# A change to a kernel

A Trainium2 kernel in raw Bass. Each change is traced through the code before it is run; then its result is given, and at the end why.

## The inputs

From the reference program:

~~~python
D_MODEL = 1024
BATCH = 1
SEQ = 512
DEPTH = 2
GRID_W = 64
CTX_LEN = 256
N_MIXERS = 2
N_MLA_LAYERS = (DEPTH + 1) // 2
N_CONV_LAYERS = DEPTH // 2
MLA_HEADS = 8
QK_NOPE = 128
QK_ROPE = 64
QK_DIM = QK_NOPE + QK_ROPE
V_DIM = 128
Q_LORA = 384
KV_LORA = 256
ROPE_FREQS = QK_ROPE // 4
ROPE_THETA = 10000.0
ATTN_SCALE = QK_DIM ** -0.5
Q_BLOCK = 128
CONV_WIDTH = 3
N_EXPERTS = 16
EC_CAPACITY = 2
D_EXPERT = 1024
EPS = 1e-6
ADA_INIT = 0.5
kernel_name = "hybrid_mla_shortconv_ecmoe_dit"
_drawn_inputs = setup_inputs
def setup_inputs(seed: int = 0) -> dict:
    key = jax.random.key(seed)
    ks = jax.random.split(key, 24)
    def nrm(k, shape, scale):
        return jax.random.normal(k, shape, jnp.float32) * scale
    return {
        "x": nrm(ks[0], (BATCH, SEQ, D_MODEL), 1.0),
        "c": nrm(ks[1], (BATCH, D_MODEL), 1.0),
        "ctx": nrm(ks[2], (BATCH, CTX_LEN, D_MODEL), 1.0),
        "c_ctx": nrm(ks[3], (D_MODEL,), 1.0),
        "norm_mix": 1.0 + nrm(ks[4], (DEPTH, D_MODEL), 0.1),
        "norm_ffn": 1.0 + nrm(ks[5], (DEPTH, D_MODEL), 0.1),
        "ada_w": nrm(ks[6], (DEPTH, D_MODEL, 6 * D_MODEL), ADA_INIT * D_MODEL ** -0.5),
        "ada_b": nrm(ks[7], (DEPTH, 6 * D_MODEL), 0.01),
        "mla_w_in": nrm(ks[8], (N_MLA_LAYERS, D_MODEL, Q_LORA + KV_LORA + QK_ROPE), D_MODEL ** -0.5),
        "mla_q_norm": 1.0 + nrm(ks[9], (N_MLA_LAYERS, Q_LORA), 0.1),
        "mla_w_qb": nrm(ks[10], (N_MLA_LAYERS, Q_LORA, MLA_HEADS * QK_DIM), Q_LORA ** -0.5),
        "mla_kv_norm": 1.0 + nrm(ks[11], (N_MLA_LAYERS, KV_LORA), 0.1),
        "mla_w_kvb": nrm(ks[12], (N_MLA_LAYERS, KV_LORA, MLA_HEADS * (QK_NOPE + V_DIM)), KV_LORA ** -0.5),
        "mla_q_gain": 1.0 + nrm(ks[13], (N_MLA_LAYERS, QK_DIM), 0.1),
        "mla_k_gain": 1.0 + nrm(ks[14], (N_MLA_LAYERS, QK_DIM), 0.1),
        "mla_w_out": nrm(ks[15], (N_MLA_LAYERS, MLA_HEADS * V_DIM, D_MODEL), (MLA_HEADS * V_DIM) ** -0.5),
        "conv_w_in": nrm(ks[16], (N_CONV_LAYERS, D_MODEL, 3 * D_MODEL), D_MODEL ** -0.5),
        "conv_w": nrm(ks[17], (N_CONV_LAYERS, CONV_WIDTH, D_MODEL), CONV_WIDTH ** -0.5),
        "conv_w_out": nrm(ks[18], (N_CONV_LAYERS, D_MODEL, D_MODEL), D_MODEL ** -0.5),
        "router_w": nrm(ks[19], (DEPTH, D_MODEL, N_EXPERTS), D_MODEL ** -0.5),
        "exp_w_gate": nrm(ks[20], (DEPTH, N_EXPERTS, D_MODEL, D_EXPERT), D_MODEL ** -0.5),
        "exp_w_up": nrm(ks[21], (DEPTH, N_EXPERTS, D_MODEL, D_EXPERT), D_MODEL ** -0.5),
        "exp_w_down": nrm(ks[22], (DEPTH, N_EXPERTS, D_EXPERT, D_MODEL), D_EXPERT ** -0.5),
    }
def setup_inputs(seed=0):
    import zlib
    import numpy as np
    out = dict(_drawn_inputs(seed))
    spreads = {}
    factors = {'ctx': 4.267,
     'ada_b': 3.113,
     'mla_q_norm': 8.0,
     'mla_kv_norm': 5.673,
     'mla_q_gain': 8.0,
     'mla_k_gain': 8.0,
     'norm_ffn': 4.217}
    for name, (base, spread) in spreads.items():
        noise = np.random.default_rng([zlib.crc32(name.encode()), seed]).standard_normal(out[name].shape)
        drawn = base * np.exp(spread * noise) if base else spread * noise
        out[name] = __import__('jax').numpy.asarray(drawn.astype(out[name].dtype))
    for name, factor in factors.items():
        out[name] = (out[name] * factor).astype(out[name].dtype)
    return out
~~~

## The kernel

This version passes the check below. Parts that the changes do not touch are left out, as marked.

~~~python
from contextlib import ExitStack
import numpy as np
import concourse.bass as bass
from concourse import mybir
F32 = mybir.dt.float32
U32 = mybir.dt.uint32
ALU = mybir.AluOpType
ACT = mybir.ActivationFunctionType
AX = mybir.AxisListType
P = 128
BANK = 512
GRID_W = 64
ROPE_THETA = 10000.0
EPS = 1e-6
EC_CAPACITY = 2
class Chain:
    def __init__(self, eng, sem):
        self.eng, self.sem, self.n = eng, sem, 0
    def link(self, ins):
        self.n = self.n + 1
        ins.then_inc(self.sem, 1)
        self.eng.wait_ge(self.sem, self.n)
# ... lines 23 to 25 left out
def build(nc, x, c, ctx, c_ctx, norm_mix, norm_ffn, ada_w, ada_b, mla_w_in, mla_q_norm, mla_w_qb,
          mla_kv_norm, mla_w_kvb, mla_q_gain, mla_k_gain, mla_w_out, conv_w_in, conv_w, conv_w_out,
          router_w, exp_w_gate, exp_w_up, exp_w_down, ident_in, rope_in, tok_in, out):
    _, T, D = x.shape
    CX = ctx.shape[1]
    KEYS = CX + T
    KC = D // P
    XT, CT = T // P, CX // P
# ... lines 34 to 40 left out
    HEADS = mla_w_qb.shape[2] // QK
    PAIRS = HEADS // 2
    LAT = mla_w_in.shape[2]
    VD = mla_w_kvb.shape[2] // HEADS - NOPE
    E, FF = exp_w_gate.shape[1], exp_w_gate.shape[3]
    CAP = EC_CAPACITY * T // E
    SCALE = float(QK) ** -0.5
    HALF = D // 2
    SCR = KEYS // 2
    GROUP = 4 * BANK
    FIRST_TILES = [(0, 1), (1, 1), (2, 2), (4, 2), (6, 2)]
    FIRST_LOADS = len(FIRST_TILES)
    GROUPS = [((0, 0), (0, 1)), ((0, 2), (0, 3)), ((0, 4), (1, 4)), ((1, 0), (1, 1)), ((1, 2), (1, 3))]
# ... lines 54 to 56 left out
    with es:
        def sb(name, cols, dt=F32, rows=P):
            return es.enter_context(nc.sbuf_tensor(name, [rows, cols], dt))[:, :]
        def sem(name):
            return es.enter_context(nc.semaphore(name))
        R = [sb(f"ring{n}", KC * FF) for n in range(3)]
        W = sb("work", 24576)
        small = sb("small", 3072)
        PS = es.enter_context(nc.psum_tensor("ps", [P, 8, BANK], F32))
        def view(t, lo, *dims):
            n = int(np.prod(dims))
            v = t[:, lo:lo + n]
            if len(dims) == 2:
                v = v.rearrange("p (a b) -> p a b", b=dims[1])
            if len(dims) == 3:
                v = v.rearrange("p (a b c) -> p a b c", b=dims[1], c=dims[2])
# ... lines 73 to 85 stand in the diff
        modv = [[view(sb(f"mod{L}{n}", 2 * KC * 2), 0, 2, KC, 2) for n in "mf"] for L in range(2)]
        scl = [[view(sb(f"scl{L}{n}", KC * 2), 0, KC, 2) for n in "mf"] for L in range(2)]
        gate_mix, gate_ffn = sb("gate_mix", D), sb("gate_ffn", HALF)
# ... lines 89 to 106 stand in the diff
        lg_const, lg = sb("lg_const", E), sb("lg", E)
        xn_dram = nc.dram_tensor("xn_rows", (T, D), F32, kind="Internal").ap()
# ... lines 109 to 150 left out
        slot_rows = [view(t, lo, 4, FF) for t, lo in SLOT_AT]
        slot_cols = [view(t, lo, KC, HALF) for t, lo in SLOT_AT]
# ... lines 153 to 159 stand in the diff
        def slot_of(L, n):
# ... lines 161 to 171 left out
        def last_use(sl):
# ... lines 173 to 178 stand in the diff
        zT = view(W, 16384, KC, T)
        c_sb = view(W, 20480, 2, T)
# ... lines 181 to 196 left out
        def halves_of(u):
# ... lines 198 to 200 left out
            lo, hi = slice(0, KC // 2), slice(KC // 2, KC)
# ... lines 202 to 212 left out
        w_out = [mla_out, [slot_cols[sl] for sl in OUT_SLOT]]
# ... lines 214 to 220 stand in the diff
        rows_in_s = [sem("ctx_in"), sem("x_in0"), sem("x_in1")]
        win_in, wq_in, wkv_in = [sem(f"win_in{n}") for n in range(3)], sem("wq_in"), sem("wkv_in")
        mixw_in = [sem("mla_out_in")]
# ... lines 224 to 232 left out
        gate_in, gate_added, gate_mm = [sem("gate_in0"), sem("gate_in1")], sem("gate_added"), sem("gate_mm")
        unit_in = [sem("unit_in0"), sem("unit_in1")]
        ada_main, ada_rows, ada_sum, ada_out, mod_ready = (sem(n) for n in (
# ... lines 236 to 243 left out
        dve_step, act_step, pool_step = sem("dve_step"), sem("act_step"), sem("pool_step")
        conv_mm, p1_copied, joined = (sem(n) for n in ("conv_mm", "p1_copied", "joined"))
        h_summed, w_summed, z_ready, x_final = (sem(n) for n in ("h_summed", "w_summed", "z_ready", "x_final"))
# ... lines 247 to 258 stand in the diff
            "used", "half_used", "xs_in0_", "xs_in1_", "xs_T", "xs_mod",
# ... lines 260 to 262 left out
        WIN_CUTS = (0, 2, 4, KC)
# ... lines 264 to 284 left out
        def quarter(rows, q):
            lo = (q // 4) * HALF + q % 4
            return rows[:, lo:lo + HALF - 3:4]
        def nth(t, h):
# ... lines 289 to 294 stand in the diff
        block = es.enter_context(nc.Block())
        @block.sync
        def _(sp):
# ... lines 298 to 315 left out
            def load_first(u):
                k0, nk = FIRST_TILES[u]
                for kind in range(2):
                    lo = kind * D + k0 * P
# ... lines 320 to 356 left out
            for h in range(2):
                sp.dma_start(rope_gain[:, h, :], (mla_q_gain, mla_k_gain)[h][:, NOPE:QK].to_broadcast([P, ROPE])).then_inc(misc_in, 16)
                for m in range(2):
                    sp.dma_start(rope_cs[:, m, :, :].rearrange("p (t h) f -> p t h f", h=2)[:, :, h, :],
                                  rope_in[m].rearrange("(t p) f -> p t f", p=P)).then_inc(misc_in, 16)
            load_mix_bias(0)
            load_ffn_bias(0)
# ... lines 364 to 369 stand in the diff
                             ).then_inc(gate_in[h], 16)
            for n in range(UNITS):
# ... lines 372 to 390 left out
                for kk in range(2):
                    rows, buf = slice((2 * kp + kk) * P, (2 * kp + kk + 1) * P), ada_buf[n % 2][:, kk, :]
# ... lines 393 to 397 left out
            def load_chunk(L, n):
# ... lines 399 to 401 left out
                if n in SPLIT:
                    step = 4 // PIECES[n]
                    for piece in range(PIECES[n] - 1):
                        lo = piece * step
# ... lines 406 to 411 left out
            def load_ring(L):
                for n in RING[SLOTS:]:
                    if L == 0 and place_before(n) == ASIDE + 1:
                        sp.wait_ge(used[0], ASIDE + 1)
                        load_mix_bias(1)
# ... lines 417 to 438 stand in the diff
            for h, done in ((0, mixw_in[0]), (1, out_half_in)):
# ... lines 440 to 443 left out
            sp.dma_start(acc, x[0].rearrange("(t p) d -> p t d", p=P)).then_inc(xres_in, 16)
# ... lines 445 to 461 stand in the diff
                sl = CONV_SLOT[m, h]
                sp.dma_start(slot_cols[sl], conv_w_in[0, :, m * D + h * HALF:m * D + (h + 1) * HALF].rearrange("(k p) n -> p k n", p=P)
# ... lines 464 to 485 left out
            sp.wait_ge(z_ready, 2 * KC // 2)
# ... lines 487 to 502 stand in the diff
                sp.wait_ge(added[1], XT * (E - 1) + t + 1)
                sp.dma_start(out_rows[t * P:(t + 1) * P, :], acc[:, t, :]).then_inc(out_stored, 16)
            sp.wait_ge(out_stored, 16 * XT)
        @block.tensor
        def _(pe):
            mm, tr = nc.tensor.matmul, nc.tensor.transpose
# ... lines 509 to 522 left out
            def first_T(u):
                rows = 64 * FIRST_TILES[u][1]
# ... lines 525 to 531 left out
            def slices_sum(c, acc_w, bank):
                pe.wait_ge(slice_added, c * KC)
                for g in range(4):
# ... lines 535 to 556 stand in the diff
            tr(PS[:, 7, 0:2 * KC], cond_rows[0:2 * KC, :], ident[0:2 * KC, 0:2 * KC]).then_inc(setup_T, 1)
# ... lines 558 to 844 left out
            def mixer_out(L):
# ... lines 846 to 865 left out
                def rows(t, h):
                    pe.wait_ge(x_new[L], nth(t, h))
                    if t >= 1:
                        pe.wait_ge((xT_a, xT_d)[h][L], t)
                    elif L == 0:
                        pe.wait_ge(pT_a, 8 * PAIRS)
                        pe.wait_ge(pT_d, XT * PAIRS)
                    for q in range(4):
                        last = tr(PS[:, 4 + h, q * P:(q + 1) * P], quarter(acc[:, t, :], 4 * h + q), ident)
                    last.then_inc(xT_ps, 1)
                def logits(t, h):
                    pe.wait_ge((xT_a, xT_d)[h][L], t + 1)
                    if h == 0:
                        pe.wait_ge(cst_ok, 3 * L + 3)
                        if 1 <= t < XT - 1:
                            pe.wait_ge(lg_neg, XT * L + t)
                    for q in range(4):
                        k = 4 * h + q
                        last = mm(parts_at(t)[32 * q:32 * q + 32, :], router_w2[L][:, k * E:(k + 2) * E], xT[:, k * P:(k + 1) * P],
                                  start=h == 0, stop=h == 1)
                    if h == 1:
                        last.then_inc(part_ps[L], 1)
                def fold_logits(t):
                    pe.wait_ge(part_ok, XT * L + t + 1)
                    if t >= 1:
                        pe.wait_ge(lg_neg, XT * L + t)
                    mm(PS[:, 6, 2 * P:2 * P + E], lg_part, fold, start=True, stop=True).then_inc(lg_done, 1)
                def constant():
                    for q in range(4):
                        for h in range(2):
                            k = 4 * h + q
                            last = mm(PS[32 * q:32 * q + 32, 6, 3 * P:3 * P + 1], router_w2[L][:, k * E:(k + 2) * E],
                                      modv[L][1][:, 0, k, 0:1], start=h == 0, stop=h == 1)
                    last.then_inc(cst_ps, 1)
# ... lines 900 to 913 stand in the diff
# ... lines 914 to 950 left out
                logits(2, 1)
# ... lines 952 to 993 stand in the diff
                                if m == 0:
                                    pe.wait_ge(aside_in, 16 * 5 * (L + 1))
                            elif m == 0 and n in SPLIT:
                                pe.wait_ge(half_in[SPLIT.index(n)], 16 * (PIECES[n] - 1) * (L + 1))
                            elif m == 0 or n in SPLIT and m == 4 - 4 // PIECES[n]:
                                pe.wait_ge(slot_in[sl], 16 * loads_of(L, n))
                            for h in range(2):
                                last = mm(PS[64 * h:64 * h + 64, bank, :], lhsT[:, m * P + 64 * j:m * P + 64 * j + 64],
                                          aside[m][h] if n == ASIDE else slot_rows[sl][:, m, h * BANK:(h + 1) * BANK],
                                          start=j == 0 and m == 0, stop=j == 1 and m == 3)
                            if n in FREED and m < 3 and (m + 1) % (4 // FREED[n]) == 0:
                                last.then_inc(half_used[L], 1)
                        last.then_inc(used[L], 1)
# ... lines 1007 to 1012 left out
                def spread_first(e, r):
# ... lines 1014 to 1018 left out
# ... lines 1019 to 1037 stand in the diff
                        pe.wait_ge(hidT_ok[L], e)
                    pe.wait_ge(hid_ok[L], e + 1)
                    for q in range(4):
                        last = tr(PS[:, 3, q * P:(q + 1) * P], quarter(hid, q), ident)
# ... lines 1042 to 1051 stand in the diff
                    pe.wait_ge(added[L], XT * (E - 1) + max(t - 1, 0))
# ... lines 1053 to 1064 left out
            def conv_product(u, q):
# ... lines 1066 to 1068 left out
                lo, hi, t0, t1 = slice(0, KC // 2), slice(KC // 2, KC), slice(0, T // 2), slice(T // 2, T)
# ... lines 1070 to 1124 left out
        def _(act):
# ... lines 1126 to 1141 left out
            def first_rows(u):
                rows = 64 * FIRST_TILES[u][1]
                act.wait_ge(ada_main, u + 1)
                f(ada_part[0][0:rows, (u % 4) * P:(u % 4 + 1) * P], PS[0:rows, 6, 0:P], ACT.Copy).then_inc(ada_rows, 1)
# ... lines 1146 to 1281 left out
            def router_part(L):
# ... lines 1283 to 1317 left out
                    deviation(t + 1)
# ... lines 1319 to 1324 stand in the diff
                        act.wait_ge(hid_T[L], e)
                    f(hid, PS[:, 0, :], ACT.Silu).then_inc(silu_ok, 1)
# ... lines 1327 to 1351 left out
        def _(dve):
# ... lines 1353 to 1410 left out
            def take_gate_rows(c):
                dve.wait_ge(misc_in, 16 * 12)
                for half in range(2):
                    row = gate_mix[:, half * BANK:(half + 1) * BANK]
                    v.tensor_tensor(row, PS[:, GATE_BANKS[c][half], :], row, ALU.add).then_inc(gate_rows, 1)
# ... lines 1416 to 1459 left out
            def add_slice(k):
# ... lines 1461 to 1463 left out
                else:
                    dve.wait_ge(slice_added, k)
                    ins = v.scalar_tensor_tensor(out=ada_acc, in0=ada_slice[k % 3], scalar=cond_T[:, k, 0:1], in1=ada_acc,
# ... lines 1467 to 1537 left out
            def add_gate(L, k):
# ... lines 1539 to 1543 left out
                else:
                    dve.wait_ge(gate_added, KC * L + k)
                    ins = v.scalar_tensor_tensor(out=gate_mix if L == 1 and k == KC - 1 else rows, in0=rows, scalar=cond_T[:, k, 0:1],
# ... lines 1547 to 1551 left out
            def add_unit(n):
# ... lines 1553 to 1558 left out
                else:
                    dve.wait_ge(unit_added, n)
                    ins = v.tensor_tensor(sums, PS[:, UNIT_BANK[n], :], sums, ALU.add)
# ... lines 1562 to 1694 left out
            for n in range(2):
# ... lines 1696 to 1707 stand in the diff
                    dve.wait_ge(mo_done[L], nth(t, h))
# ... lines 1709 to 1722 left out
                def gates(t):
                    dve.wait_ge(lg_done, XT * L + t + 1)
                    dve.wait_ge(r_ok, XT * L + t + 1)
                    own.link(v.scalar_tensor_tensor(out=lg, in0=PS[:, 6, 2 * P:2 * P + E], scalar=stat[:, 8 + t:9 + t], in1=lg_const,
                                                    op0=ALU.mult, op1=ALU.add))
                    v.tensor_reduce(stat[:, 16:17], lg, AX.X, ALU.min).then_inc(lg_neg, 1)
# ... lines 1729 to 1752 stand in the diff
# ... lines 1753 to 1762 left out
# ... lines 1763 to 1831 stand in the diff
                def pick_rows(e):
                    if e == 0:
                        dve.wait_ge(tok_ok, 16 * 2 * (L + 1))
                    else:
                        dve.wait_ge(spread[L], 2 * e)
                    v.tensor_scalar(pick, tok_ids, row_f[:, e:e + 1], None, ALU.is_equal).then_inc(pick_ok, 1)
                def add_rows(e, r):
                    dve.wait_ge(spread[L], 2 * e + r + 1)
                    for t in (2 * r, 2 * r + 1):
# ... lines 1841 to 1847 stand in the diff
                    dve.wait_ge(silu_ok, E * L + e + 1)
                    dve.wait_ge(used[L], 6 * e + 4)
# ... lines 1850 to 1865 stand in the diff
                b = 4 + 2 * (t % 2)
                v.tensor_tensor(row, PS[:, b:b + 2, :], row, ALU.add).then_inc(added[L], 1)
# ... lines 1868 to 1981 left out
        def _(pool):
            g = nc.gpsimd
            own = Chain(pool, pool_step)
# ... lines 1985 to 2001 left out
            def experts(L):
# ... lines 2003 to 2017 stand in the diff
# ... lines 2018 to 2054 left out
~~~

## The check

Each version is built for the chip and then run in the instruction-level simulator with its race detector on. The run must end, and the outputs must be finite and agree with the reference within bounds. A version can fail by a data race, a semaphore race, a deadlock, NaN or inf, wrong values, a read of memory that it has not written, or a refusal by the build. The simulator fills memory that was never written with NaN and refuses most reads of bytes that still belong to an earlier tile.

## Change 1, to the kernel above

~~~diff
--- before.py
+++ after.py
@@ -73,13 +73,13 @@
             return v
         ident = sb("ident", P)
         cond_rows, vec_rows, ffn_rows = W[:, 20736:20736 + P], W[:, 20864:20864 + P], W[:, 20992:20992 + HALF]
-        vec = sb("vec", P)
+        vec = sb("vec", 79)
         ffn_vec = sb("ffn_vec", 48)
         NR, NFR = 79, 12
         V_NM, V_ADA, V_QN, V_KVN, V_GQ, V_GK, V_CONV = 0, 16, 48, 51, 53, 54, 55
         cond_T = view(sb("cond_T", KC * 32), 0, KC, 32)
-        eps, half_no = sb("eps", 1), sb("half_no", 1)
-        ones = sb("ones", 1)
+        columns = sb("columns", 5)
+        eps, half_no, ones, cst, gqk = (columns[:, n:n + 1] for n in range(5))
         ada_both = sb("ada_part", 2 * BANK)
         ada_part = [ada_both[:, n * BANK:(n + 1) * BANK] for n in range(2)]
         junk = W[:, 20480:20480 + D]
@@ -89,18 +89,25 @@
         router_w2 = [sb(f"router{L}", (KC + 1) * E) for L in range(2)]
         router = [view(r, 0, KC, E) for r in router_w2]
         fold = sb("fold", E)
-        cst = sb("cst", 1)
         rope_cs = view(W, 23552, 2, XT * 2, 2 * RF)
         rope_gain = view(W, 22272, 2, ROPE)
-        gqk = sb("gqk", 1)
         stat = sb("stat", 96)
         smal = sb("smal", 64)
         probs = sb("probs", E)
-        aff = view(sb("aff", XT * E), 0, XT, E)
-        aff_room = sb("affT", T)
-        affT = aff_room[0:E, :]
-        lists = [small[0:E, 2 * D + P * n:2 * D + P * n + P] for n in range(7)]
-        lg_part = small[:, 2 * D + 7 * P:2 * D + 8 * P]
+        aff = view(sb("aff", XT * (E + 1)), 0, XT, E + 1)
+        earlier, slot_iota = sb("earlier", P), smal
+        above, rank = view(stat, 72, XT, 5), stat[:, 20:20 + XT]
+        aff_room = sb("aff_room", T)
+        EARLY = 2 * D + BANK
+        lg_part = small[:, EARLY:EARLY + P]
+        tops = [small[0:E, lo:lo + CAP] for lo in (EARLY + P, 2 * P)]
+        numbers = [small[0:E, lo:lo + CAP] for lo in (EARLY + P + CAP, 2 * P + CAP)]
+        affT = [small[0:E, lo:lo + 2 * P] for lo in (EARLY + 2 * P, 0)]
+        rows_v, rows_f = (small[0:E, 3 * P + CAP * n:3 * P + CAP * (n + 1)] for n in range(2))
+        behind = affT[1][:, 0:CAP]
+        slots_v, slots_i = rows_v, numbers[1]
+        tested, aff_rows = small[:, 2 * D:2 * D + 2 * P], small[:, 2 * D + 2 * P:2 * D + 4 * P]
+        one_hot_r, one_hot = view(small, 2 * D, XT, CAP), view(small, 2 * D + XT * CAP, XT, CAP)
         row_no = sb("row_no", E, U32)
         gate_e = sb("gate_e", E)
         row_f = sb("row_f", E)
@@ -153,7 +160,7 @@
         CONV_SLOT = {(1, 0): 6, (2, 0): 7, (0, 0): 8, (1, 1): 0, (2, 1): 1, (0, 1): 2}
         OUT_SLOT, HT1_SLOT, SUMS_SLOT = (6, 5), 3, 4
         CHUNKS = 6 * E
-        ASIDE = 3
+        ASIDE = 4
         RING = [n for n in range(CHUNKS) if n != ASIDE]
         PIECES = {RING[SLOTS]: 4, RING[SLOTS + 1]: 2, RING[SLOTS + 3]: 2}
         SPLIT = sorted(PIECES)
@@ -173,6 +180,9 @@
             return max(m for m in RING if slot_of(0, m) == sl)
         def conv_loads(sl):
             return 1 + sum(slot_of(0, m) == sl for m in RING)
+        def aside_rows(L):
+            return (exp_w_gate, exp_w_up, exp_w_down)[ASIDE % 6 // 2][L, ASIDE // 6][ASIDE % 2 * HALF:(ASIDE % 2 + 1) * HALF, :].rearrange(
+                "(p m) n -> p m n", m=4)
         FREED = {place_before(n): PIECES[n] for n in SPLIT}
         hT1 = slot_cols[HT1_SLOT]
         xnc = view(W, 16384, XT, D)
@@ -214,7 +224,7 @@
         mixT = [oT, zT]
         acc = view(W, 12288, XT, D)
         xT, xnt = view(small, 0, D), view(small, D, D)
-        hid, y_s, pick, tok_ids, xs, xsT = (view(small, n * BANK, BANK) for n in range(6))
+        xs, xsT, pick, tok_ids, y_s, hid = (view(small, n * BANK, BANK) for n in range(6))
         hidT = hid
         aside = [(gate_mix[:, 0:BANK], gate_mix[:, BANK:D]), ada_part, (pick, tok_ids), (y_s, aff_room)]
         cond_in, vec_in, misc_in = sem("cond_in"), sem("vec_in"), sem("misc_in")
@@ -247,12 +257,14 @@
         out_stored, w_scaled, gate_rows = sem("out_stored"), sem("w_scaled"), sem("gate_rows")
         def layer_sems(*names):
             return [[sem(f"{n}{L}") for L in range(2)] for n in names]
-        mo_done, x_new, xT_a, xT_d, part_ps, affT_sb = layer_sems("mo_done", "x_new", "xT_a", "xT_d", "part_ps", "affT_sb")
+        mo_done, x_new, xT_a, xT_d, part_ps = layer_sems("mo_done", "x_new", "xT_a", "xT_d", "part_ps")
+        affT_sb = sem("affT_sb")
         sq, r_ok, xn_ready, xT_ps = (sem(n) for n in ("sq", "r_ok", "xn_ready", "xT_ps"))
         part_ok, lg_done, lg_neg, lg_exp, lg_aff, affT_ps = (sem(n) for n in (
             "part_ok", "lg_done", "lg_neg", "lg_exp", "lg_aff", "affT_ps"))
         xn_st0, xn_st1 = layer_sems("xn_st0_", "xn_st1_")
         cst_ps, cst_ok, slots_f, slots_T, slots_ready = (sem(n) for n in ("cst_ps", "cst_ok", "slots_f", "slots_T", "slots_ready"))
+        count_in = sem("count_in")
         aside_in, tok_ok, pick_ok, silu_ok = sem("aside_in"), sem("tok_ok"), sem("pick_ok"), sem("silu_ok")
         (used, half_used, xs_in0, xs_in1, xs_T, xs_mod, hid_ok, hid_T, hidT_ok,
          y_ok, spread, added) = layer_sems(
@@ -289,6 +301,10 @@
             return 2 * t + h + 1 if t < 2 else XT + (t - 1) + 2 * h
         def parts_at(t):
             return PS[:, 6, 0:P] if t < XT - 1 else PS[:, 7, 2 * P:3 * P]
+        def gates_at(t):
+            return PS[0:E, (7, 7, 0, 7)[t], 0:P]
+        def row_at(t):
+            return PS[:, (7, 7, 0, 7)[t], P:2 * P]
         MOD_BANK = [None, 3, 4, 1, 4]
         GATE_BANKS = [None, (0, 1), None, None, (5, 6)]
         GATE_BANK = 5
@@ -364,6 +380,7 @@
             for L in range(2):
                 sp.dma_start(router[L].rearrange("p (j m) e -> p j m e", m=4),
                              router_w[L].rearrange("(j p m) e -> p j m e", p=P, m=4)).then_inc(misc_in, 16)
+            sp.dma_start(earlier, tok_in[0:1, 0:P].to_broadcast([P, P])).then_inc(count_in, 16)
             sp.wait_ge(lat_done, LAT_DONE)
             def load_gate(L, h):
                 sp.dma_start(gate_w[h], ada_w[L, 4 * h * P:4 * (h + 1) * P, 5 * D:6 * D].rearrange("(k p) n -> p k n", p=P)
@@ -417,22 +434,14 @@
                     if n not in SPLIT:
                         sp.wait_ge(used[L], place_before(n) + 1)
                     load_chunk(L, n)
-            def load_aside(L, m, h):
-                n = ASIDE
-                rows = (exp_w_gate, exp_w_up, exp_w_down)[n % 6 // 2][L, n // 6][n % 2 * HALF:(n % 2 + 1) * HALF, :].rearrange(
-                    "(p m) n -> p m n", m=4)
-                if h is None:
-                    whole = (gate_mix, ada_both, small[:, 2 * BANK:4 * BANK])[m]
-                    sp.dma_start(whole, rows[:, m, :]).then_inc(aside_in, 16)
-                else:
-                    sp.dma_start(aside[m][h], rows[:, m, h * BANK:(h + 1) * BANK]).then_inc(aside_in, 16)
+            def load_aside(L, m):
+                sp.dma_start((gate_mix, ada_both, small[:, 2 * BANK:4 * BANK])[m], aside_rows(L)[:, m, :]).then_inc(aside_in, 16)
+            def load_aside_half(L):
+                sp.dma_start(aff_room, aside_rows(L)[:, 3, BANK:FF]).then_inc(aside_in, 16)
             def load_aside_rest(L):
                 sp.wait_ge(xn_st0[L], 16 * XT // 2)
                 sp.wait_ge(xn_st1[L], 16 * XT // 2)
-                load_aside(L, 2, None)
-                sp.wait_ge(slots_f, 2 * L + 1)
-                sp.wait_ge(xs_in0[L], 16)
-                load_aside(L, 3, 1)
+                load_aside(L, 2)
             sp.wait_ge(proj, 10 * PAIRS)
             load_chunk(0, 0)
             load_chunk(0, 1)
@@ -445,17 +454,16 @@
             sp.wait_ge(krs_ready, PAIRS)
             for n in RING[2:8]:
                 load_chunk(0, n)
+            load_aside_half(0)
             sp.wait_ge(mo_done[0], nth(XT - 1, 0))
             load_chunk(0, RING[8])
             sp.wait_ge(mo_done[0], 2 * XT)
             load_chunk(0, RING[9])
             load_chunk(0, RING[10])
             sp.wait_ge(x_new[0], 2 * XT)
-            load_aside(0, 0, None)
-            sp.wait_ge(part_ps[0], XT)
-            load_aside(0, 3, 0)
+            load_aside(0, 0)
             sp.wait_ge(ada_sum, FIRST_LOADS + PAIRS)
-            load_aside(0, 1, None)
+            load_aside(0, 1)
             load_aside_rest(0)
             load_ring(0)
             def load_conv(m, h):
@@ -487,16 +495,15 @@
             load_ffn_bias(1)
             load_chunk(1, RING[6])
             load_chunk(1, RING[7])
+            load_aside_half(1)
             sp.wait_ge(mo_done[1], nth(XT - 1, 0))
-            load_aside(1, 1, None)
+            load_aside(1, 1)
             load_chunk(1, RING[8])
             sp.wait_ge(mo_done[1], 2 * XT)
             load_chunk(1, RING[9])
             load_chunk(1, RING[10])
-            sp.wait_ge(part_ps[1], XT)
-            load_aside(1, 3, 0)
             sp.wait_ge(gate_mm, 2)
-            load_aside(1, 0, None)
+            load_aside(1, 0)
             load_aside_rest(1)
             load_ring(1)
             for t in range(XT):
@@ -535,22 +542,28 @@
                     last = mm(PS[32 * g:32 * g + 32, bank, :], ones.to_broadcast([P, 32]), acc_w[:, g * BANK:(g + 1) * BANK],
                               start=True, stop=True)
                 last.then_inc(ada_main, 1)
+            def gate_half(L, acc_w, bank, h):
+                return mm(PS[64 * h:64 * h + 64, bank, :], ones.to_broadcast([P, 64]), acc_w[:, h * HALF:(h + 1) * HALF],
+                          start=True, stop=True)
             def gate_sum(L, acc_w, bank):
                 pe.wait_ge(gate_added, KC * (L + 1))
-                for h in range(2):
-                    last = mm(PS[64 * h:64 * h + 64, bank, :], ones.to_broadcast([P, 64]), acc_w[:, h * HALF:(h + 1) * HALF],
-                              start=True, stop=True)
-                last.then_inc(gate_mm, 1)
-            def ada_collect(c):
+                gate_half(L, acc_w, bank, 0)
+                gate_half(L, acc_w, bank, 1).then_inc(gate_mm, 1)
+            def ada_turn(c):
                 first = GROUPS[c][0][1]
                 sums = ada_part[c % 2]
                 for q in range(4):
                     cols = sums[:, q * P:(q + 1) * P] if first == 0 else quarter(sums, q)
                     last = tr(PS[:, MOD_BANK[c], q * P:(q + 1) * P], cols, ident)
-                if first == 2:
+                return last
+            def ada_gate(c, h):
+                return mm(PS[:, GATE_BANKS[c][h], :], ident[:, 32 * h:32 * h + 1].to_broadcast([P, P]), ada_part[c % 2],
+                          start=True, stop=True)
+            def ada_collect(c):
+                last = ada_turn(c)
+                if GROUPS[c][0][1] == 2:
                     for h in range(2):
-                        last = mm(PS[:, GATE_BANKS[c][h], :], ident[:, 32 * h:32 * h + 1].to_broadcast([P, P]), sums,
-                                  start=True, stop=True)
+                        last = ada_gate(c, h)
                 last.then_inc(ada_sum, 1)
             pe.wait_ge(cond_in, 48)
             pe.wait_ge(silu_c, 1)
@@ -900,14 +913,19 @@
                 def fold_constant():
                     pe.wait_ge(cst_ok, 3 * L + 1)
                     mm(PS[:, 6, 2 * P + E:2 * P + 2 * E], cst.to_broadcast([P, P]), fold, start=True, stop=True).then_inc(cst_ps, 1)
-                def keep_clock(n):
-                    for _ in range(n):
-                        mm(PS[:, 2, :], ident, acc[:, 0, 0:BANK], start=True, stop=True)
                 def gates_T(t):
                     pe.wait_ge(lg_aff, XT * L + t + 1)
-                    if t >= 1:
-                        pe.wait_ge(affT_sb[L], t)
-                    tr(PS[0:E, 7, 0:P], aff[:, t, :], ident).then_inc(affT_ps, 1)
+                    tr(row_at(t), aff[:, t, 0:1].to_broadcast([P, P]), ident).then_inc(affT_ps, 1)
+                    tr(gates_at(t), aff[:, t, 0:E], ident).then_inc(affT_ps, 1)
+                def first_rows():
+                    pe.wait_ge(slots_f, 4 * L + 1)
+                    for q in range(4):
+                        for h in range(2):
+                            for t in range(XT):
+                                last = mm(PS[:, 3 if q else 2, q * P + h * CAP:q * P + (h + 1) * CAP], quarter(acc[:, t, :], 4 * h + q),
+                                          one_hot_r[:, t, :], start=t == 0, stop=t == XT - 1)
+                        if q == 0 or q == 3:
+                            last.then_inc(xs_T[L], 1)
                 def tile(t):
                     product(t, 0, range(0, 4))
                     if t == 0:
@@ -952,42 +970,58 @@
                 product(3, 1, range(4, 6))
                 fold_logits(2)
                 product(3, 1, range(6, 8))
-                rows(3, 1)
-                logits(3, 1)
-                fold_logits(3)
                 gates_T(2)
-                gates_T(3)
                 if L == 0:
                     pe.wait_ge(pT_a, 8 * PAIRS)
                     pe.wait_ge(pT_d, XT * PAIRS)
                     pe.wait_ge(unit_added, UNITS)
-                    pe.wait_ge(sq, XT)
-                    ada_collect(PAIRS - 1)
-                    ada_collect(PAIRS)
+                    pe.wait_ge(sq, XT - 1)
+                    ada_turn(PAIRS - 1).then_inc(ada_sum, 1)
+                rows(3, 1)
+                if L == 0:
+                    ada_turn(PAIRS)
+                logits(3, 1)
+                fold_logits(3)
+                if L == 0:
+                    ada_gate(PAIRS, 0)
                 else:
-                    gate_sum(1, gate_mix, GATE_BANK)
-                pe.wait_ge(sq, XT * (L + 1))
-                keep_clock((7, 8)[L])
-                for n in range(2):
-                    pe.wait_ge(slots_f, 2 * L + n + 1)
-                    tr(PS[:, (7, 0)[n], 0:E], lists[3 + n], ident[0:E, 0:E]).then_inc(slots_T, 1)
-                keep_clock((3, 4)[L])
+                    pe.wait_ge(gate_added, KC * (L + 1))
+                    gate_half(1, gate_mix, GATE_BANK, 0)
+                gates_T(3)
+                if L == 0:
+                    ada_gate(PAIRS, 1).then_inc(ada_sum, 1)
+                else:
+                    gate_half(1, gate_mix, GATE_BANK, 1).then_inc(gate_mm, 1)
+                first_rows()
             def experts(L):
                 def rows_T(e):
-                    pe.wait_ge((xs_in0, xs_in1)[e % 2][L], 16 * (e // 2) + 16)
-                    if e >= 1:
-                        pe.wait_ge(xs_mod[L], e + 3)
+                    pe.wait_ge((xs_in0, xs_in1)[e % 2][L], 16 * ((e + 1) // 2))
+                    pe.wait_ge(xs_mod[L], e + 3)
                     if e >= 2:
                         pe.wait_ge(y_ok[L], e - 1)
                     for q in range(4):
-                        last = tr(PS[:, 3 if e == 0 and q else 2, q * P:(q + 1) * P], quarter(xs, q), ident)
-                        if e == 0 and q == 0 or q == 3:
-                            last.then_inc(xs_T[L], 1)
-                def halves(bank, lhsT, n0):
+                        last = tr(PS[:, 3 if e == 1 else 2, q * P:(q + 1) * P], quarter(xs, q), ident)
+                    last.then_inc(xs_T[L], 1)
+                def first_slots():
+                    pe.wait_ge(slots_f, 4 * L + 2)
+                    for h in range(2):
+                        for t in range(XT):
+                            last = mm(PS[64 * h:64 * h + 64, 7, 0:E + 1], one_hot[:, t, :], aff[:, t, :], start=t == 0, stop=t == XT - 1)
+                    last.then_inc(slots_T, 1)
+                def slots_turned():
+                    pe.wait_ge(silu_ok, E * L + 1)
+                    for n in range(2):
+                        pe.wait_ge(slots_f, 4 * L + n + 3)
+                        for h in range(2):
+                            last = mm(PS[64 * h:64 * h + 64, (7, 0)[n], 0:E], (slots_i, slots_v)[n], ident[0:E, 0:E], start=True, stop=True)
+                        last.then_inc(slots_T, 1)
+                def halves(bank, lhsT, n0, amid=None, at=0):
                     for j in range(2):
                         n = n0 + j
                         sl = None if n == ASIDE else slot_of(L, n)
                         for m in range(4):
+                            if amid is not None and (j, m) == (1, at):
+                                amid()
                             if n == 0:
                                 pe.wait_ge(xs_mod[L], m + 1)
                             if n == ASIDE:
@@ -1019,19 +1053,19 @@
                     elif L == 0:
                         pe.wait_ge(gate_rows, 2)
                     spread_tile(e, 2 * r)
-                rows_T(0)
+                pe.wait_ge(affT_sb, XT * (L + 1))
                 for e in range(E):
                     if e >= 1:
                         pe.wait_ge(xs_mod[L], e + 4)
                     if e >= 1:
                         pe.wait_ge(silu_ok, E * L + e)
-                    halves(0, xsT, 6 * e)
+                    halves(0, xsT, 6 * e, first_slots if e == 0 else None)
                     if e >= 1:
                         spread_first(e - 1, 0)
                         spread_tile(e - 1, 1)
                         pe.wait_ge(hid_ok[L], e)
                     halves(1, xsT, 6 * e + 2)
-                    if e < E - 1:
+                    if 1 <= e < E - 1:
                         rows_T(e + 1)
                     if e >= 1:
                         spread_first(e - 1, 1)
@@ -1042,10 +1076,12 @@
                     last.then_inc(hid_T[L], 1)
                     if e >= 1:
                         spread_tile(e - 1, 3)
+                    else:
+                        slots_turned()
                     pe.wait_ge(hidT_ok[L], e + 1)
-                    if e < E - 1:
+                    if 1 <= e < E - 1:
                         pe.wait_ge(xs_mod[L], e + 5)
-                    halves(2, hidT, 6 * e + 4)
+                    halves(2, hidT, 6 * e + 4, (lambda: rows_T(1)) if e == 0 else None, 3)
                 pe.wait_ge(y_ok[L], E)
                 pe.wait_ge(pick_ok, E * L + E)
                 for t in range(XT):
@@ -1319,6 +1355,8 @@
                 exponent(XT - 1)
                 store_xn(XT - 1)
             def experts(L):
+                act.wait_ge(slots_T, 3 * L + 1)
+                act.dma_start(y_s, aside_rows(L)[:, 3, 0:BANK]).then_inc(aside_in, 16)
                 for e in range(E):
                     act.wait_ge(used[L], 6 * e + 2)
                     if e >= 1:
@@ -1696,12 +1734,17 @@
                 add_unit(n)
             for i in range(PAIRS):
                 pair(i)
+            def modulate_first(L, qs):
+                A, B = scl[L][1], modv[L][1]
+                for q in qs:
+                    dve.wait_ge(xs_T[L], 1 + (q >= 1))
+                    for h in range(2):
+                        k, cols = 4 * h + q, slice(q * P + h * CAP, q * P + (h + 1) * CAP)
+                        last = v.tensor_scalar(xsT[:, cols], PS[:, 3 if q else 2, cols], A[:, k, 0:1], B[:, 0, k, 0:1], ALU.mult, ALU.add)
+                    last.then_inc(xs_mod[L], 1)
             def router_part(L):
                 A = scl[L][1]
-                rows_v, rows_f, rows_d, slots_i, slots_v, tops, numbers = lists
-                rows_m = rows_d
-                top_v = [tops[:, n * CAP:(n + 1) * CAP] for n in range(2)]
-                top_i = [numbers[:, n * CAP:(n + 1) * CAP].bitcast(U32) for n in range(2)]
+                top_v, top_i = tops, [n.bitcast(U32) for n in numbers]
                 def add_mix(t, h):
                     cols = slice(h * HALF, (h + 1) * HALF)
                     row, prod = acc[:, t, cols], PS[:, 2 * (t % 2) + h, :]
@@ -1729,24 +1772,47 @@
                 def weigh(t):
                     dve.wait_ge(lg_exp, XT * L + t + 1)
                     own.link(v.reciprocal(stat[:, 19:20], stat[:, 17:18]))
-                    v.tensor_scalar(aff[:, t, :], probs, stat[:, 19:20], None, ALU.mult).then_inc(lg_aff, 1)
+                    v.tensor_scalar(aff[:, t, 0:E], probs, stat[:, 19:20], None, ALU.mult).then_inc(lg_aff, 1)
                 def take_gates(t):
-                    dve.wait_ge(affT_ps, XT * L + t + 1)
-                    v.tensor_copy(affT[:, t * P:(t + 1) * P], PS[0:E, 7, 0:P]).then_inc(affT_sb[L], 1)
+                    dve.wait_ge(affT_ps, 2 * (XT * L + t) + 2)
+                    v.tensor_copy(affT[t // 2][:, t % 2 * P:(t % 2 + 1) * P], gates_at(t)).then_inc(affT_sb, 1)
+                def keep_row(t):
+                    dve.wait_ge(affT_ps, 2 * (XT * L + t) + 2)
+                    own.link(v.tensor_copy(aff_rows[:, t * P:(t + 1) * P], row_at(t)))
+                def count(t, n, row, op, to):
+                    v.tensor_scalar(to[:, 0:row.shape[1]], row, aff[:, t, 0:1], None, op, ALU.add, accum_out=above[:, t, n:n + 1])
+                def count_own(t, row, to):
+                    count(t, 3, row, ALU.is_gt, to)
+                    return v.scalar_tensor_tensor(out=to[:, P:2 * P], in0=row, scalar=aff[:, t, 0:1], in1=earlier, op0=ALU.is_equal, op1=ALU.mult,
+                                                  accum_out=above[:, t, 4:5])
+                def first_rows():
+                    own.link(v.tensor_reduce(rank, above, AX.X, ALU.add))
+                    for t in range(XT):
+                        last = v.tensor_scalar(one_hot_r[:, t, :], slot_iota, rank[:, t:t + 1], stat[:, 8 + t:9 + t], ALU.is_equal, ALU.mult)
+                    last.then_inc(slots_f, 1)
+                    v.tensor_tensor(one_hot, rank.unsqueeze(2).to_broadcast([P, XT, CAP]),
+                                    slot_iota.unsqueeze(1).to_broadcast([P, XT, CAP]), ALU.is_equal).then_inc(slots_f, 1)
+                    take_gates(XT - 2)
+                    take_gates(XT - 1)
                 def best(n, r0, r1):
                     if r0 == 0:
-                        dve.wait_ge(affT_sb[L], 2 * n + 2)
-                    now = affT[:, n * 2 * P:(n + 1) * 2 * P]
+                        dve.wait_ge(affT_sb, XT * L + 2 * n + 2)
+                    now = affT[n]
                     for r in range(r0, r1):
                         top = top_v[n][:, 8 * r:8 * r + 8]
                         own.link(v.max(top, now))
                         own.link(v.max_index(top_i[n][:, 8 * r:8 * r + 8], top, now))
                         if r < CAP // 8 - 1:
                             own.link(v.match_replace(now, top, now, -1.0))
-                def pair_of(t):
-                    return t.rearrange("p (a b) -> p a b", a=2)
-                def twice(t):
-                    return t.unsqueeze(1).to_broadcast([E, 2, CAP])
+                if L == 0:
+                    dve.wait_ge(count_in, 16)
+                    v.memset(above, 0.0)
+                    v.tensor_scalar(slot_iota, earlier[:, 0:CAP], 0.5, None, ALU.mult)
+                    own.link(v.tensor_tensor(tested[:, 0:P], earlier, ident, ALU.mult))
+                    own.link(v.tensor_reduce(aff[:, 0, E:E + 1], tested[:, 0:P], AX.X, ALU.add))
+                    for t in range(1, XT):
+                        v.tensor_scalar(aff[:, t, E:E + 1], aff[:, 0, E:E + 1], float(2 * P * t), None, ALU.add)
+                    own.link(v.tensor_scalar(earlier, earlier, aff[:, 0, E:E + 1], None, ALU.is_lt))
                 dve.wait_ge(cst_ps, 2 * L + 1)
                 v.tensor_copy(cst, PS[:, 6, 3 * P:3 * P + 1]).then_inc(cst_ok, 1)
                 v.tensor_tensor(router[L], router[L], A[:, :, 0:1].to_broadcast([P, KC, E]), ALU.mult).then_inc(cst_ok, 1)
@@ -1763,69 +1829,86 @@
                 root(0)
                 add_mix(1, 0)
                 chain(0)
+                keep_row(0)
                 add_mix(1, 1)
+                count_own(0, aff_rows[:, 0:P], tested)
                 take_xT(1)
                 root(1)
                 add_mix(2, 0)
                 chain(1)
-                best(0, 0, 2)
+                keep_row(1)
+                count(0, 0, aff_rows[:, P:2 * P], ALU.is_gt, tested)
+                count(1, 0, aff_rows[:, 0:P], ALU.is_ge, tested[:, P:2 * P])
+                best(0, 0, 1)
+                count_own(1, aff_rows[:, P:2 * P], tested)
                 add_mix(3, 0)
-                best(0, 2, 5)
+                best(0, 1, 4)
                 add_mix(2, 1)
+                best(0, 4, 5)
                 take_xT(2)
                 root(2)
                 best(0, 5, 6)
                 take_parts(2)
                 best(0, 6, 7)
                 gates(2)
+                weigh(2)
                 add_mix(3, 1)
-                own.link(v.max(top_v[0][:, CAP - 8:CAP], affT[:, 0:2 * P]))
-                weigh(2)
+                dve.wait_ge(affT_ps, 2 * (XT * L + 2) + 2)
+                count(0, 1, row_at(2), ALU.is_gt, tested)
+                count(1, 1, row_at(2), ALU.is_gt, tested[:, P:2 * P])
                 take_xT(3)
-                v.max_index(top_i[0][:, CAP - 8:CAP], top_v[0][:, CAP - 8:CAP], affT[:, 0:2 * P])
                 take_parts(3)
+                count(2, 0, aff_rows, ALU.is_ge, tested)
                 root(3)
                 gates(3)
-                take_gates(2)
-                rev = slice(CAP - 1, None, -1)
-                v.tensor_copy(rows_v[:, 0:CAP], top_v[0][:, rev])
-                v.tensor_copy(rows_f[:, 0:CAP], top_i[0][:, rev])
+                count_own(2, row_at(2), tested)
                 weigh(3)
-                take_gates(3)
-                best(1, 0, CAP // 8)
-                late, early = top_v[1], rows_v[:, 0:CAP]
-                v.tensor_scalar(pair_of(slots_i), twice(top_i[1]), float(2 * P), None, ALU.add)
-                own.link(v.tensor_tensor(rows_m[:, 0:CAP], early, late, ALU.is_ge))
-                v.copy_predicated(pair_of(slots_i), twice(rows_m[:, 0:CAP].bitcast(U32)), twice(rows_f[:, 0:CAP])).then_inc(slots_f, 1)
-                v.tensor_tensor(pair_of(slots_v), twice(early), twice(late), ALU.max).then_inc(slots_f, 1)
-                dve.wait_ge(slots_T, 2 * L + 1)
-                v.tensor_scalar(row_no, PS[:, 7, 0:E], 2.0, half_no, ALU.mult, ALU.add).then_inc(slots_ready, 1)
-                v.tensor_scalar(row_f, PS[:, 7, 0:E], 2.0, half_no, ALU.mult, ALU.add)
-                dve.wait_ge(slots_T, 2 * L + 2)
-                v.tensor_copy(gate_e, PS[:, 0, 0:E])
-                if L == 1:
+                dve.wait_ge(lg_aff, XT * (L + 1))
+                count(3, 0, aff_rows, ALU.is_ge, xT)
+                count(3, 1, row_at(2), ALU.is_ge, xT[:, 2 * P:3 * P])
+                dve.wait_ge(affT_ps, 2 * XT * (L + 1) - 1)
+                for t in range(3):
+                    count(t, 2, row_at(3), ALU.is_gt, xT[:, (3 + t) * P:(4 + t) * P])
+                own.link(count_own(3, row_at(3), xT[:, 6 * P:8 * P]))
+                first_rows()
+                if L == 0:
+                    dve.wait_ge(mod_ready, FIRST_LOADS + 2)
+                else:
                     dve.wait_ge(misc_in, 16 * 14)
-                    dve.wait_ge(gate_mm, 2)
-                    own.link(v.tensor_tensor(gate_ffn, PS[:, GATE_BANK, :], gate_ffn, ALU.add))
+                modulate_first(L, (0,))
                 if L == 0:
                     ada_take(PAIRS - 1)
                     ada_take(PAIRS)
-                    dve.wait_ge(mod_ready, FIRST_LOADS + 3)
+                else:
+                    dve.wait_ge(gate_mm, 2)
+                    v.tensor_tensor(gate_ffn, PS[:, GATE_BANK, :], gate_ffn, ALU.add)
+                modulate_first(L, range(1, 4))
+                best(0, 7, 8)
+                rev = slice(CAP - 1, None, -1)
+                v.tensor_copy(rows_v, top_v[0][:, rev])
+                own.link(v.tensor_copy(rows_f, top_i[0][:, rev]))
+                best(1, 0, 1)
+                dve.wait_ge(slots_T, 3 * L + 1)
+                v.tensor_tensor(row_f[:, 0:1], PS[:, 7, E:E + 1], half_no, ALU.add)
+                v.tensor_copy(gate_e[:, 0:1], PS[:, 7, 0:1])
+                best(1, 1, CAP // 8)
+                v.tensor_scalar(slots_i, top_i[1], float(2 * P), None, ALU.add)
+                own.link(v.tensor_tensor(behind, rows_v, top_v[1], ALU.is_ge))
+                v.copy_predicated(slots_i, behind.bitcast(U32), rows_f).then_inc(slots_f, 1)
+                v.tensor_tensor(slots_v, rows_v, top_v[1], ALU.max).then_inc(slots_f, 1)
+                dve.wait_ge(slots_T, 3 * L + 2)
+                v.tensor_scalar(row_no[:, 1:E], PS[:, 7, 1:E], 2.0, half_no, ALU.mult, ALU.add).then_inc(slots_ready, 1)
+                v.tensor_scalar(row_f[:, 1:E], PS[:, 7, 1:E], 2.0, half_no, ALU.mult, ALU.add)
+                dve.wait_ge(slots_T, 3 * L + 3)
+                v.tensor_copy(gate_e[:, 1:E], PS[:, 0, 1:E])
             def experts(L):
                 A, B = scl[L][1], modv[L][1]
-                def modulate_first():
-                    for q in range(4):
-                        dve.wait_ge(xs_T[L], 1 + (q >= 1))
-                        for h in range(2):
-                            k, cols = 4 * h + q, slice(q * P + h * CAP, q * P + (h + 1) * CAP)
-                            last = v.tensor_scalar(xsT[:, cols], PS[:, 3 if q else 2, cols], A[:, k, 0:1], B[:, 0, k, 0:1], ALU.mult, ALU.add)
-                        last.then_inc(xs_mod[L], 1)
                 def modulate(e):
                     dve.wait_ge(xs_T[L], e + 2)
                     a = A[:, :, 0].rearrange("p (h q) -> p q h", h=2)
                     b = B[:, 0, :, 0].rearrange("p (h q) -> p q h", h=2)
                     rows_m = xsT.rearrange("p (q h m) -> p q h m", q=4, h=2)
-                    rows_s = PS[:, 2, :].rearrange("p (q h m) -> p q h m", q=4, h=2)
+                    rows_s = PS[:, 3 if e == 1 else 2, :].rearrange("p (q h m) -> p q h m", q=4, h=2)
                     shape = [P, 4, 2, CAP]
                     own.link(v.tensor_tensor(rows_m, rows_s, a.unsqueeze(3).to_broadcast(shape), ALU.mult))
                     v.tensor_tensor(rows_m, rows_m, b.unsqueeze(3).to_broadcast(shape), ALU.add).then_inc(xs_mod[L], 1)
@@ -1841,7 +1924,6 @@
                         row = acc[:, t, :].rearrange("p (a b) -> p a b", a=2)
                         b = 4 + 2 * (t % 2)
                         v.tensor_tensor(row, PS[:, b:b + 2, :], row, ALU.add).then_inc(added[L], 1)
-                modulate_first()
                 for e in range(E):
                     if e >= 1:
                         add_rows(e - 1, 0)
@@ -1850,16 +1932,18 @@
                     if e >= 1:
                         dve.wait_ge(hid_T[L], e)
                     v.tensor_tensor(hid, hid, PS[:, 1, :], ALU.mult).then_inc(hid_ok[L], 1)
+                    if e == 0 and L == 0:
+                        take_gate_rows(PAIRS)
                     if e < E - 1:
                         modulate(e + 1)
                     if e >= 1:
                         add_rows(e - 1, 1)
-                    elif L == 0:
-                        take_gate_rows(PAIRS)
-                    pick_rows(e)
+                        pick_rows(e)
                     dve.wait_ge(used[L], 6 * e + 6)
                     v.scalar_tensor_tensor(out=y_s, in0=PS[:, 2, :], scalar=gate_e[:, e:e + 1],
                                            in1=gate_ffn, op0=ALU.mult, op1=ALU.mult).then_inc(y_ok[L], 1)
+                    if e == 0:
+                        pick_rows(e)
             def add_last(L, t):
                 dve.wait_ge(spread[L], 2 * (E - 1) + t + 1)
                 row = acc[:, t, :].rearrange("p (a b) -> p a b", a=2)
@@ -2003,15 +2087,15 @@
                 xn_half = xn_dram.rearrange("t (h d) -> (t h) d", h=2)
                 def gather(e):
                     s = e % 2
-                    if e >= 1:
-                        pool.wait_ge(xs_T[L], e + 1)
+                    pool.wait_ge(xs_T[L], e + 1)
                     g.indirect_dma_start(out=xs, out_offset=None, in_=xn_half,
                                          in_offset=bass.IndirectOffsetOnAxis(ap=row_no[:, e:e + 1], axis=0)
                                          ).then_inc((xs_in0, xs_in1)[s][L], 16)
                 pool.wait_ge(xn_st0[L], 16 * XT // 2)
                 pool.wait_ge(xn_st1[L], 16 * XT // 2)
                 pool.wait_ge(slots_ready, L + 1)
-                for e in range(E):
+                pool.wait_ge(slots_T, 3 * (L + 1))
+                for e in range(1, E):
                     gather(e)
                     if e == 1:
                         pool.wait_ge(used[L], ASIDE + 1)
~~~

### Trace

1. The diff, in order.
 - `vec` becomes 79 wide; `columns` packs `eps`, `half_no`, `ones`, `cst`, `gqk`.
 - `aff` gains a column per tile. `affT`, `tops`, `numbers`, `rows_v`, `tested`, `aff_rows`, `one_hot_r` and `one_hot` are laid over `small`; `above` and `rank` over `stat`; `slot_iota` is `smal`.
 - `ASIDE` goes from 3 to 4, with `aside_rows`. The order of `xs, xsT, pick, tok_ids, y_s, hid` changes.
 - `affT_sb` is one semaphore; `count_in` is new.
 - SP: `earlier` is loaded and the aside loads are reordered.
 - PE: `ada_collect` and `gate_sum` are split, gates go to banks 7/0, and `first_rows`, `first_slots`, `slots_turned` and an `amid` hook are added.
 - ACT: one aside DMA into `y_s`.
 - DVE: ranking by counts, `modulate_first` moved into `router_part`, `take_gate_rows` and `pick_rows` moved.
 - Pool: gathers start at e=1.

2. Spaces in `small` (3072 columns). `xs` 0:512, `xsT` 512:1024, `pick` 1024:1536, `tok_ids` 1536:2048, `y_s` 2048:2560, `hid` 2560:3072. `lg_part` 2560:2688, `tops[0]` 2688:2752, `numbers[0]` 2752:2816, `affT[0]` 2816:3072. `affT[1]` 0:256, `tops[1]` 256:320, `numbers[1]` 320:384, `rows_v` 384:448, `rows_f` 448:512. All fit. `vec` at 79 equals `NR`.

3. Does the rank cover every pair of tiles? Tile 0 fills n=0 (row 1), 1 (row 2), 2 (row 3), 3 and 4. Tile 1 has n=0 with `is_ge`, and 1, 2. Tile 2 has n=0 over both early rows, and n=2. Tile 3 has n=0, 1. The two unwritten entries, (2,1) and (3,2), are zeroed by `v.memset(above, 0.0)`. `earlier` is read for `slot_iota` and the diagonal before `is_lt` overwrites it on the same queue, with links between. Correct.

4. Bank 7: may a transpose clear bits in the middle of the `logits(3, ·)` group? `gates_T(2)` now precedes `logits(3, 1)`, but `(7, 7, 0, 7)[2]` sends it to bank 0, and `gates_T(3)` comes after. `ada_turn` uses banks 1 and 4. The group survives. The exact place of `logits(3, 0)` is left out.

5. `gates_T` lost its `affT_sb` wait. Trip t=1 waits `lg_aff` 2, which comes from `weigh(1)`. On DVE that follows the linked `keep_row(0)`, so row 0 has been read. For t=3, `lg_aff` 4 follows every earlier read of bank 7. Ordered.

6. Removed `sq` waits: `first_rows` writes banks 2 and 3 after `slots_f` 4L+1, which comes after `gates(3)` waited `r_ok` for all four tiles. `product(3, ·)` was consumed by `add_mix(3, ·)` before that. Enough on the printed lines.

7. Aside count: the half into `aff_room`, m=0, m=1, m=2 and the ACT DMA make five, matching `16 * 5 * (L + 1)`. `ada_sum` still gains two: `ada_turn(PAIRS - 1)` and `ada_gate(PAIRS, 1)`.

8. `take_gate_rows(PAIRS)` now precedes `modulate(1)` and waits `misc_in` 192. The printed loader calls `load_mix_bias(1)` after `used[0]` reaches 5, the end of chunk 4, which is j=0 of `halves(2, ...)`. `rows_T(1)` sits at j=1, m=3, after that increment. This part alone makes no cycle.

9. Gather counts: `rows_T(1)` waits `xs_in1` 16, `rows_T(2)` waits `xs_in0` 16, `rows_T(3)` waits `xs_in1` 32. `(e + 1) // 2` gives 1, 1, 2. `xs_T` is 2 after `first_rows`; `gather(1)` waits 2, and `modulate(1)` waits 3, supplied by `rows_T(1)`. They agree.

10. `hid` against the early lists: at e=0 ACT writes all of `hid` after `used[L]` reaches 2 and `slots_T` 3L+1. DVE, after the last `xs_mod` increment, still runs `best(0, 7, 8)` on `affT[0]`, `tops[0]` and `numbers[0]`, and then copies `rows_v` and `rows_f` from them. Is there an order? `used` 2 follows `xs_mod` 4, and `first_slots` waits only `slots_f` 4L+2; both precede those DVE instructions. No printed line orders them. In time, chunk 1's matmuls probably outlast four short DVE instructions, so this is a possible race.

11. The `slots_T` handshake at L=0, e=0. PE increments it in `first_slots` (value 1) and twice in `slots_turned` (2, 3). The PE order is: `halves(0, xsT, 0, first_slots)`; `halves(1, xsT, 2)`; `pe.wait_ge(hid_ok[L], e + 1)`, needing 1; four `tr` of `hid`; `last.then_inc(hid_T[L], 1)`; then `else: slots_turned()`. So values 2 and 3 lie behind `hid_ok` 1.

12. Who raises `hid_ok[0]`? Only `v.tensor_tensor(hid, hid, PS[:, 1, :], ALU.mult).then_inc(hid_ok[L], 1)` in DVE's `experts`. DVE must first finish `router_part(0)`, which ends in `dve.wait_ge(slots_T, 3 * L + 2)`, needing 2, and then a wait for 3. Can `slots_T` reach 2 otherwise? `first_slots` gives 1; the Pool waits for 3, so three per layer is the design; no other increment is printed. The calls to `router_part` and `experts` are in left-out lines, but `experts` uses `gate_e` and `row_f` from the former, and its `modulate(1)` needs a gather that waits `slots_ready` from `router_part`. The order is forced.

13. Does anything release the pair? ACT's Silu can run (`used` 2), so `silu_ok` becomes 1. DVE passes `slots_T` 1, finishes `best(1, ...)`, raises `slots_f` to 4, and waits for `slots_T` 2. PE stands at `hid_ok` 1. `slots_turned`'s own waits are all satisfiable, but PE never reaches them. Pool waits at `slots_ready`. In the version before, `slots_T` was raised in the router phase, ahead of `experts`, so no such cycle existed.

14. Ranking: the cycle of steps 11 to 13 is met on every schedule in layer 0's first expert. The unordered `hid` access of step 10 comes slightly earlier in the program but depends on how the detector judges it. The forecast is that PE waits for `hid_ok` and DVE for `slots_T` for ever.

Verdict before the run: it deadlocks (chance of passing: 4 in 100).

### Result

The version failed with a data race.

~~~text
PsumBankConflict: PSUM bank conflict (core 0): DVE READ(ps) and the earlier PE WRITE(ps) both use PSUM bank 7, partitions 0-31, and nothing orders them: the earlier instruction is PE instruction #1162 and engine DVE is only synchronized with PE instructions through #1161.
Prior Instruction I-2242 :  PE Matmult out=[dt.float32@ps_set+3584:[[4096, 16], [1, 128]]] in=[dt.float32@ident_set:[[128, 128], [1, 128]], dt.float32@aff_set+51:[[68, 128], [1, 16]]] start_tensor_calc=True stop_tensor_calc=True is_transpose=True tile_size=(128, 32) tile_position=(0, 0)  update:S[affT_ps]++1
Current Instruction I-7380 : DVE TensorScalarPtr wait:S[affT_ps]>=7 out=[dt.float32@small_set+384:[[3072, 128], [1, 128]], dt.float32@stat_set+74:[[96, 128], [1, 1]]] in=[dt.float32@ps_set+3712:[[4096, 128], [1, 128]], dt.float32@aff_set:[[68, 128], [1, 1]]] op0=AluOpType.is_gt reverse0=False op1=AluOpType.add reverse1=False apply_transpose=False is_tensor_scalar_addr=False is_scalar_tensor_tensor=False is_tensor_tensor_scan=False negate_second_output=False 
~~~

## Trying a fix

Bank 7 receives two transposes in `gates_T(3)`: `row_at(3)`, raising `affT_ps` to 7, then `gates_at(3)`, raising it to 8. The named Matmult, PE #1162, is the second, on partitions 0-15. The named DVE instruction is `count(0, 2, row_at(3), ...)`. The change's line `dve.wait_ge(affT_ps, 2 * XT * (L + 1) - 1)` asks only for 7, so DVE is synchronized through #1161 and may read the bank during the other write; disjoint columns do not help. The wait must include both transposes, as in `keep_row` and `take_gates`; in layer 1 that is 16. Steps 10 to 13 find two later faults: Silu needs an order after the early lists' last use, and `slots_turned` must precede the `hid_ok` wait. These are mended too.

~~~diff
--- before.py
+++ after.py
@@ -1071,4 +1071,6 @@
                         spread_first(e - 1, 1)
                         pe.wait_ge(hidT_ok[L], e)
+                    else:
+                        slots_turned()
                     pe.wait_ge(hid_ok[L], e + 1)
                     for q in range(4):
@@ -1077,6 +1079,4 @@
                     if e >= 1:
                         spread_tile(e - 1, 3)
-                    else:
-                        slots_turned()
                     pe.wait_ge(hidT_ok[L], e + 1)
                     if 1 <= e < E - 1:
@@ -1358,4 +1358,5 @@
                 act.wait_ge(slots_T, 3 * L + 1)
                 act.dma_start(y_s, aside_rows(L)[:, 3, 0:BANK]).then_inc(aside_in, 16)
+                act.wait_ge(slots_f, 4 * L + 3)
                 for e in range(E):
                     act.wait_ge(used[L], 6 * e + 2)
@@ -1867,5 +1868,5 @@
                 count(3, 0, aff_rows, ALU.is_ge, xT)
                 count(3, 1, row_at(2), ALU.is_ge, xT[:, 2 * P:3 * P])
-                dve.wait_ge(affT_ps, 2 * XT * (L + 1) - 1)
+                dve.wait_ge(affT_ps, 2 * XT * (L + 1))
                 for t in range(3):
                     count(t, 2, row_at(3), ALU.is_gt, xT[:, (3 + t) * P:(4 + t) * P])
~~~

Waiting for 8 or 16 puts both bank 7 transposes before the counts. ACT's wait for `slots_f` 4L+3 needs only `slots_T` 3L+1, which `first_slots` supplies before Silu, so it adds no cycle; `slots_turned` then finds `silu_ok` and both `slots_f` counts and releases DVE. No space or total changes. What remains is a risk in left-out lines: `smal` and `stat` must keep `slot_iota` and the two zero entries of `above` until layer 1. Passing is more likely than not. Chance of passing: 66 in 100.

The patched version passed the check.

The pass confirms the whole patch; no hunk was run alone, nor the patched version on a chip. The full wait cures the conflict and gives up the overlap of five reads of `row_at(3)`, three in the loop and two in `count_own(3, ...)`, with the gates transpose. Silu now also waits for `best(1, ...)`; an increment after the `rows_f` copy would do. The forecast's "needs only `slots_T` 3L+1" is false: DVE also waits there for `xs_T`, among others, without a cycle.

## Why change 1 failed

The rule comes from the message: DVE may not read a PSUM bank in a 32-partition quadrant that PE writes unless something orders the two. Before the change each `gates_T` made one transpose and one increment, and `take_gates` waited for it.

A chip would be exposed too. The Trainium skill's PSUM page says that two engines on one bank and quadrant at the same time collide even at disjoint columns and raise `PSUM_COLLISION`, and that colliding reads mostly return wrong data. That the two overlap in time is likely, not run.

The trace in hindsight. Step 5 stopped short: what it says of the lost wait holds (the calls of `take_gates` for tiles 0 and 1 stand in left-out lines), but it ended "every earlier read of bank 7. Ordered." It asked only whether PE's new writes come after DVE's old reads, and never whether DVE's new read comes after both of PE's writes. Step 3 walked the counts without quoting their wait. The printed `- 1` beside two increments per `gates_T`, with 7 as the last entry for both `gates_at` and `row_at`, shows the gap.

Step 14 ranked the deadlock first, but DVE reaches the faulty count in `router_part` before either engine reaches the cycle.

The cycle of steps 11 to 13 holds on the printed lines, not run. The patched version lacks it: `slots_turned()` now precedes the `hid_ok` wait. Step 10's unordered `hid` also stands on the printed lines, not run. It too is gone: ACT waits for `slots_f` 4L+3, which DVE raises after its last use of the early lists.

To carry over. When one producer step issues two PE writes with separate increments and a consumer waits for only the first, check that something else orders the second write and the read, or that they use different PSUM banks or different 32-partition quadrants. Disjoint columns do not separate them.
